# A change to a kernel

A Trainium2 kernel in raw Bass. Each change is traced through the code before it is run; then its result is given, and at the end why.

## The inputs

From the reference program:

~~~python
D_MODEL = 1024
BATCH = 1
SEQ = 512
DEPTH = 2
CHUNK = 64
Q_BLOCK = 128
N_MIXERS = 2
EPS = 1e-6
A_HEADS = 8
A_LAT = 128
IDX_HEADS = 8
IDX_DIM = 64
TOPK_MAX = 256
A_Q_COLS = A_HEADS * A_LAT
A_IN_COLS = A_Q_COLS + A_LAT + IDX_HEADS * IDX_DIM + IDX_DIM + IDX_HEADS
B_HEADS = D_MODEL // 256
B_DK = D_MODEL // B_HEADS
B_DV = 2 * B_DK
B_IN_COLS = 2 * D_MODEL + 2 * (B_HEADS * B_DV)
ROPE_BASE = 10000.0
D_FF = 2816
CONV_W = 3
N_A = (DEPTH + N_MIXERS - 1) // N_MIXERS
N_B = DEPTH // N_MIXERS
DEPTH_2 = 1
SG_WIDTH = 512
SG_GROUPS = 8
SG_GROUP_DIM = SG_WIDTH // SG_GROUPS
CHUNK_2 = 128
CV_WIDTH = 512
CV_KERNEL = 31
SB_HEADS = 8
SB_HEAD_DIM = 64
SB_WIDTH = SB_HEADS * SB_HEAD_DIM
N_BRANCH = 3
FFN_KERNEL = 3
IN_COLS = 2 * SG_WIDTH + 2 * CV_WIDTH + 3 * SB_WIDTH + N_BRANCH * D_MODEL
_drawn_inputs = setup_inputs
def setup_inputs(seed=0):
    out = dict(first_inputs(seed))
    for name, value in second_inputs(seed + 1).items():
        if name != "x":
            out[name + "_2"] = value
    return out
def setup_inputs(seed=0):
    import zlib
    import numpy as np
    out = dict(_drawn_inputs(seed))
    spreads = {}
    factors = {'a_q_g': 8.0,
     'a_k_g': 8.0,
     'b_out_g': 5.248,
     'f_conv_b': 4.351,
     'b_gate_2': 3.345,
     'sg_ln_g_2': 19.452,
     'sg_ln_b_2': 19.006,
     'cv_ln_g_2': 11.814,
     'cv_ln_b_2': 15.373,
     'q_norm_g_2': 61.638,
     'k_norm_g_2': 69.303,
     'sg_b_2': 6.705,
     'ln2_g_2': 5.458,
     'ffn_conv_b_2': 5.713}
    for name, (base, spread) in spreads.items():
        noise = np.random.default_rng([zlib.crc32(name.encode()), seed]).standard_normal(out[name].shape)
        drawn = base * np.exp(spread * noise) if base else spread * noise
        out[name] = __import__('jax').numpy.asarray(drawn.astype(out[name].dtype))
    for name, factor in factors.items():
        out[name] = (out[name] * factor).astype(out[name].dtype)
    return out
~~~

## The kernel

This version passes the check below. Parts that the changes do not touch are left out, as marked.

~~~python
from contextlib import ExitStack
import numpy as np
from itertools import chain
import concourse.bass as bass
from concourse import mybir
F = mybir.dt.float32
R = mybir.dt.float32r
I = mybir.dt.int32
ALU = mybir.AluOpType
ACT = mybir.ActivationFunctionType
AX = mybir.AxisListType
T = 512
# ... lines 13 to 66 left out
    at, out = 0, {}
# ... lines 68 to 110 left out
STATS = ["bst", "ast", "r1", "r0", "r3", "r2", "cn", "cst"]
IQ_STATS = ["iq0", "iq1", "iq2", "iq3", "ik"]
class Plan:
    def __init__(self, mem, dram, counted=None, sems=None):
# ... lines 115 to 121 left out
        self.end = counted.end if counted else {}
        self.slot = counted.slot if counted else {}
# ... lines 124 to 126 left out
    def sig(self, name, key=None, by=1):
        n = self.count[name] = self.count.get(name, 0) + by
        self.value[name, key] = n
        return (self.sems[name] if self.sems else None), by
    def at(self, name, key=None):
        return (self.sems[name], self.known[name, key]) if self.sems else (None, 1)
    def take(self, ring, n, key):
        i = self.uses[ring] = self.uses.get(ring, -1) + 1
        self.user[ring, i] = key
        self.slot[ring, key] = i % n
# ... lines 137 to 139 left out
    def slot_of(self, ring, key):
        return self.slot.get((ring, key), 0)
# ... lines 142 to 180 left out
    def ps(self, key):
        return self.m["banks"][self.slot["ps", key]]
    def ahead(self, key, early=False):
        return self.index[key] + 1 + (RING if early else LEAD)
def bank(P, e, key, hold=False):
    b = P.free[0] if P.longest_free else min(P.free, key=lambda x: (x - P.turn) % 8)
    P.free.remove(b)
    P.turn = b + 1
    prev = P.user.get(("ps", b))
    P.user["ps", b] = key
    P.slot["ps", key] = b
# ... lines 192 to 196 left out
def drop(P, key):
    P.free.append(P.slot["ps", key])
# ... lines 199 to 201 left out
        at, w = P.places[P.order[i]]
# ... lines 203 to 221 left out
def lo_to(P, e, n):
    while P.lo_n < min(n, len(P.order)):
# ... lines 224 to 227 left out
        e.tensor_tensor(lo, raw, hi.bitcast(F), ALU.subtract).then_inc(*P.sig("w_lo", i))
def unit(P, e, key, end):
    if key not in P.index:
        P.index[key] = len(P.order)
# ... lines 232 to 236 left out
    P.unit_end[i] = end
# ... lines 238 to 244 left out
def feature(P, e, key, rows, of=None, off=0, ready=None, hold=False):
# ... lines 246 to 270 left out
def stat_mm(P, e, name, n, row, src, ready, half=False, first=False):
# ... lines 272 to 277 left out
    t.then_inc(*P.sig("stat", (name, row)))
# ... lines 279 to 291 left out
def spread_mm(P, e, name, r, row, hold=False):
    b = bank(P, e, (name, "spread", row), hold)
    y = P.small(name, 4 * r)[1]
    e.wait_ge(*P.at("rstd", name))
    for j in range(4):
        l = y[:, j * r + row:j * r + row + 1].to_broadcast([128, 128])
        t = e.matmul(b[:, j * 128:(j + 1) * 128], l, P.con(C_ID), start=True, stop=True)
    t.then_inc(*P.sig("spread", (name, row)))
def act_root(P, e, name, r):
    a, y, t = P.small(name, 4 * r)
    e.wait_ge(*P.at("st", (name, 0)))
    e.activation(t, a, ACT.Sqrt).then_inc(*P.sig("root", name))
# ... lines 304 to 307 left out
def dve_rstd(P, e, name, r, n, last, norm=None):
    a, y, t = P.small(name, 4 * r)
    src = P.ps((name, "sum"))[:, 0:4 * r]
    e.wait_ge(*P.at("stat", (name, last)))
    if norm is None:
        e.tensor_scalar(a, src, 1.0 / n, EPS, ALU.mult, ALU.add).then_inc(*P.sig("st", (name, 0)))
    else:
        e.wait_ge(*P.at("norm_eps", norm))
        two = lambda v: v.rearrange("p (j r) -> p j r", j=4)
        e.scalar_tensor_tensor(two(a), two(src), 1.0 / n, P.norm_eps().unsqueeze(2).to_broadcast([128, 4, r]), ALU.mult,
                               ALU.add).then_inc(*P.sig("st", (name, 0)))
    P.end["ps", (name, "sum")] = ("st", (name, 0))
    e.wait_ge(*P.at("root", name))
    e.reciprocal(y, t).then_inc(*P.sig("st", (name, 1)))
    e.wait_ge(*P.at("st", (name, 1)))
    e.tensor_tensor(t, y, y, ALU.mult).then_inc(*P.sig("st", (name, 2)))
    e.wait_ge(*P.at("st", (name, 2)))
    e.tensor_tensor(t, t, a, ALU.mult).then_inc(*P.sig("st", (name, 3)))
    e.wait_ge(*P.at("st", (name, 3)))
    e.tensor_scalar(t, t, -0.5, 1.5, ALU.mult, ALU.add).then_inc(*P.sig("st", (name, 4)))
    e.wait_ge(*P.at("st", (name, 4)))
    e.tensor_tensor(y, y, t, ALU.mult).then_inc(*P.sig("rstd", name))
# ... lines 330 to 337 left out
    e.activation(P.H(k, 0), P.X(k), ACT.Identity, scale=P.par(ph, k)).then_inc(*P.sig("h_hi", (ph, k)))
# ... lines 339 to 346 left out
def dve_acc(P, e, ph, k):
    acc = P.m["ACC"][:, :]
    if k == 1:
        e.wait_ge(*P.at("acc0", ph))
    else:
        e.wait_ge(*P.at("acc", (ph, k - 1)))
    e.wait_ge(*P.at("sq", (ph, k)))
    e.tensor_tensor(acc, acc, P.SQ(P.slot_of("SQ", (ph, k))), ALU.add).then_inc(*P.sig("acc", (ph, k)))
    P.end["SQ", (ph, k)] = ("acc", (ph, k))
def dve_x_lo(P, e, ph, k):
    e.wait_ge(*P.at("h_hi", (ph, k)))
    e.scalar_tensor_tensor(P.H(k, 1), P.X(k), P.par(ph, k), P.H(k, 0).bitcast(F), ALU.mult, ALU.subtract).then_inc(
# ... lines 359 to 363 left out
def pe_sum(P, e, ph):
    bank(P, e, (ph, "sum"))
    stat_mm(P, e, ph, 1, 0, P.m["ACC"][:, :], ("acc", (ph, 7)), first=True)
def dve_norm(P, e, ph):
    dve_rstd(P, e, ph, 1, 1024, 0)
# ... lines 369 to 379 left out
def pe_ffn(P, e, L, ph):
    def up(g):
        for p in range(*FFN_GROUPS[g]):
            for m in (p, FT + p):
# ... lines 384 to 386 left out
                if m == 1:
                    spread_mm(P, e, ph, 1, 0)
# ... lines 389 to 399 left out
def act_ffn(P, e, L, ph, after, g_end, sc_end):
    fp = P.m["FP"]
    def up(g):
        for p in range(*FFN_GROUPS[g]):
            s = 2 * (p % 2)
            for m, slot in ((p, s), (FT + p, s + 1)):
                key = ("up", L, m)
                if p == 0 and slot == 0:
                    hi_to(P, e, P.ahead(key))
                    act_root(P, e, ph, 1)
# ... lines 410 to 415 left out
                if p >= 2:
                    e.wait_ge(*P.at(*(("mul", (L, p - 2)) if slot == s else ("g_lo", (L, p - 2)))))
                e.wait_ge(*P.at("f_u", key))
                e.activation(P.sc(slot * T), P.ps(key), ACT.Identity, bias=fp[:, 4 * m + 3:4 * m + 4],
# ... lines 420 to 441 left out
def dve_ffn(P, e, L, ph, after, sc_end):
# ... lines 443 to 446 left out
    def up(g):
        for p in range(*FFN_GROUPS[g]):
            s = 2 * (p % 2)
            for m, slot in ((p, s), (FT + p, s + 1)):
                key, c = ("up", L, m), P.sc(slot * T)
# ... lines 452 to 468 left out
            e.tensor_tensor(P.G(8192 + p % 16 * T), cb, P.G(p % 16 * T).bitcast(F), ALU.subtract).then_inc(
# ... lines 470 to 498 left out
def pe_ret(P, e):
# ... lines 500 to 505 left out
    for part in range(2):
        for z in range(2):
# ... lines 508 to 510 left out
            if (part, z) == (1, 0):
                spread_mm(P, e, "nm1", 1, 0)
    for h in range(4):
# ... lines 514 to 537 left out
        def root():
            bank(P, e, (name, "sum"))
            stat_mm(P, e, name, 1, 0, P.m["ACC"][:, :], ("acc", (name, 3)), first=True)
        def spread():
            for i in range(4):
                drop(P, ("ret", h, i))
            spread_mm(P, e, name, 1, 0, True)
# ... lines 545 to 568 left out
def act_ret(P, e, after, g_end):
# ... lines 570 to 583 left out
    for part in range(2):
        qk_casts(0, part)
        if part == 0:
            act_root(P, e, "nm1", 1)
        qk_split(0, part)
    act_scale(P, e, "nm1", r_scale(P))
    for h in range(4):
# ... lines 591 to 612 left out
        if h < 3:
            cast(("bqk", 2 * (h + 1)))
            act_root(P, e, name, 1)
            cast(("bqk", 2 * (h + 1) + 1))
        else:
            act_root(P, e, name, 1)
# ... lines 619 to 637 left out
def dve_ret(P, e, after, sc_end):
# ... lines 639 to 642 left out
    def turned(h, part):
# ... lines 644 to 659 left out
        e.tensor_tensor(r_ta(P, 0), r_ta(P, 0), r_ta(P, 1), ALU.subtract).then_inc(*P.sig("turn", (h, 2 * part)))
        e.wait_ge(*P.at("ta", (h, part, 3)))
        e.tensor_tensor(r_ta(P, 2), r_ta(P, 2), r_ta(P, 3), ALU.add).then_inc(*P.sig("turn", (h, 2 * part + 1)))
        for z in range(2):
            i = 2 * part + z
            e.wait_ge(*P.at("qk_hi", (h, i)))
            e.tensor_tensor(r_qk(P, i, 1), r_ta(P, 2 * z), r_qk(P, i, 0).bitcast(F), ALU.subtract).then_inc(
# ... lines 667 to 684 left out
    for h in range(4):
        for j in range(4):
            e.wait_ge(*P.at("v_hi", (h, j)))
            b = P.ps((("bv", h), j))
            e.tensor_tensor(r_v(P, j, 1), b, r_v(P, j, 0).bitcast(F), ALU.subtract).then_inc(*P.sig("v_lo", (h, j)))
            P.end["ps", (("bv", h), j)] = ("v_lo", (h, j))
        for j in range(4):
# ... lines 692 to 703 left out
            e.tensor_tensor(r_s(P, j, 1), P.TMP(i)[:, 0:n], r_s(P, j, 0).bitcast(F), ALU.subtract).then_inc(
# ... lines 705 to 714 left out
        dve_rstd(P, e, name, 1, 512, 0, "nm1")
# ... lines 716 to 719 left out
        def y_low(i):
            key = ("ry", h, i)
            e.wait_ge(*P.at("y_hi", (h, i)))
            e.tensor_tensor(r_y(P, h, i, 1), P.TMP(P.slot_of("TMP", key)), r_y(P, h, i, 0).bitcast(F), ALU.subtract).then_inc(
# ... lines 724 to 795 left out
    at = 0
# ... lines 797 to 804 left out
def pe_dsa(P, e):
    def stat(name, n, row, key, half, first):
        stat_mm(P, e, name, n, row, P.SQ(P.slot_of("SQ", ("d", key))), ("sq", ("d", key)), half, first)
        P.end["SQ", ("d", key)] = ("stat", (name, row))
# ... lines 809 to 816 left out
    def key_stat():
# ... lines 818 to 822 left out
        t.then_inc(*P.sig("stat", ("ik", 0)))
        P.end["SQ", ("d", ("aik",))] = ("stat", ("ik", 0))
    def query_stat(j):
        bank(P, e, (f"iq{j}", "sum"))
        stat(f"iq{j}", 2, 0, ("aiq", j), True, True)
# ... lines 828 to 846 left out
    def pair(j):
        if j == 0:
            key_stat()
        query_stat(j)
        if j == 3:
            spread_mm(P, e, "ik", 1, 0, True)
        index(j)
    P.longest_free = True
# ... lines 855 to 858 left out
    for j in range(3):
        half_feature(P, e, ("aiq", j + 1), P.hs(), lambda: pair(j))
    half_feature(P, e, ("ac",), P.hs(), lambda: pair(3))
    def keys():
        bank(P, e, ("kst", "sum"))
        stat("kst", 1, 0, ("ac",), False, True)
# ... lines 865 to 867 left out
    def first_query():
        stat("ast", 4, 0, ("aq", 0), False, True)
        spread_mm(P, e, "kst", 1, 0)
# ... lines 871 to 876 left out
    half_feature(P, e, ("aq", 2), P.hs(), lambda: stat("ast", 4, 1, ("aq", 1), False, False))
    half_feature(P, e, ("aq", 3), P.hs(), lambda: stat("ast", 4, 2, ("aq", 2), False, False))
# ... lines 879 to 891 left out
        for kt in range(qb + 1):
# ... lines 893 to 903 left out
        for kt in range(qb + 1):
# ... lines 905 to 908 left out
    for n in range(D_STEPS):
# ... lines 910 to 912 left out
        if n == 0:
            stat("ast", 4, 3, ("aq", 3), False, False)
# ... lines 915 to 919 left out
        if h:
            stat("bst", 4, h - 4, ("aq", h), False, h == 4)
# ... lines 922 to 924 left out
    P.longest_free = False
# ... lines 926 to 928 left out
def act_dsa(P, e, after):
# ... lines 930 to 934 left out
        e.activation(d_iq(P, j, 0), P.ps(u), ACT.Identity, scale=P.par("aiq")).then_inc(*P.sig("ix_hi", j))
# ... lines 936 to 949 left out
        e.activation(d_raw(P, h), P.ps(u), ACT.Identity, scale=P.par("aq")).then_inc(*P.sig("q_raw", h))
# ... lines 951 to 963 left out
    act_root(P, e, "nm0", 1)
# ... lines 965 to 967 left out
    act_root(P, e, "ik", 1)
    for j in range(3):
        act_root(P, e, f"iq{j}", 2)
# ... lines 971 to 973 left out
    act_root(P, e, "iq3", 2)
# ... lines 975 to 980 left out
    act_root(P, e, "kst", 1)
# ... lines 982 to 992 left out
    def logits(k, qb, h):
# ... lines 994 to 997 left out
        e.activation(d_pb(P, k % 4)[:, 0:n], d_ms(P, k % 2)[:, 0:n], ACT.Exp, bias=cl[:, 0:1], scale=-1.0,
# ... lines 999 to 1019 left out
    for n in range(D_STEPS):
        if n == 0:
            act_root(P, e, "ast", 4)
        if n == 11:
            act_root(P, e, "bst", 4)
# ... lines 1025 to 1034 left out
def dve_dsa(P, e, after):
    def index_low(j):
# ... lines 1037 to 1041 left out
        e.scalar_tensor_tensor(lo, src, par, hi.bitcast(F), ALU.mult, ALU.subtract).then_inc(*P.sig("ix_lo", j))
# ... lines 1043 to 1061 left out
    def weights(j):
        dve_rstd(P, e, f"iq{j}", 2, 64, 0, "nm0")
        w = P.m["SM"][:, 384:416].rearrange("p (j h) -> p j h", j=4)[:, :, 2 * j:2 * j + 2]
        e.wait_ge(*P.at("rstd", f"iq{j}"))
        e.wait_ge(*P.at("wi", 0))
        e.tensor_tensor(w, w, P.small(f"iq{j}", 8)[1].rearrange("p (j r) -> p j r", j=4), ALU.mult).then_inc(
            *P.sig("wi", j + 1))
# ... lines 1069 to 1078 left out
    def largest():
        m8 = P.m["SM"][:, 416:424]
        for qb in (2, 1, 3):
# ... lines 1082 to 1084 left out
            for it in range(D_TOPK):
                e.wait_ge(*P.at("tk", (qb, it, 1)))
                e.max(m8, src).then_inc(*P.sig("tk", (qb, it, 0)))
                e.wait_ge(*P.at("tk", (qb, it, 0)))
                e.match_replace(w, m8, src, GONE).then_inc(*P.sig("tk", (qb, it + 1, 1)))
                src = w
                if it < D_TOPK - 1:
# ... lines 1092 to 1111 left out
    for j in range(4):
        index_low(j)
        if j == 0:
            dve_rstd(P, e, "ik", 1, 64, 0, "nm0")
        weights(j)
# ... lines 1117 to 1120 left out
    dve_rstd(P, e, "kst", 1, 128, 0, "nm0")
# ... lines 1122 to 1162 left out
    def low(k, qb, h):
# ... lines 1164 to 1167 left out
        e.tensor_tensor(lo, src, hi.bitcast(F), ALU.subtract).then_inc(*P.sig("p_lo", k))
        P.end["ps", ("tn", k)] = ("p_lo", k)
    def values(k, qb, h):
# ... lines 1171 to 1175 left out
        e.tensor_tensor(lo, P.ps(("vl", qb, s)).rearrange("p (h c) -> p h c", h=4), hi.bitcast(F),
                        ALU.subtract).then_inc(*P.sig("o_lo", (qb, s)))
        P.end["ps", ("vl", qb, s)] = ("o_lo", (qb, s))
    for n in range(D_STEPS):
# ... lines 1180 to 1182 left out
        if n == 0:
            dve_rstd(P, e, "ast", 4, 128, 3, "nm0")
            negative("ast")
        if n == 11:
            dve_rstd(P, e, "bst", 4, 128, 3, "nm0")
# ... lines 1188 to 1195 left out
def pool_dsa(P, e):
    def cast(key):
        lo_to(P, e, P.ahead(key))
    def query(h):
        e.wait_ge(*P.at("q_hi", h))
        e.tensor_tensor(d_q(P, h, 1), d_raw(P, h), d_q(P, h, 0).bitcast(F), ALU.subtract).then_inc(*P.sig("q_lo", h))
# ... lines 1202 to 1207 left out
    e.tensor_tensor(d_k(P, 1), P.TMP(P.slot_of("TMP", ("k", 0))), d_k(P, 0).bitcast(F), ALU.subtract).then_inc(
# ... lines 1209 to 1211 left out
    e.tensor_tensor(d_c(P, 1), P.TMP(P.slot_of("TMP", ("ct",))), d_c(P, 0).bitcast(F), ALU.subtract).then_inc(
# ... lines 1213 to 1253 left out
def c_soft(P, hd, kt):
    return P.sc(2048 + T * hd if kt % 2 == 0 else 5120 + 384 * hd, T - 128 * kt)
def c_soft_hi(P, hd, kt):
    n = T - 128 * kt
    return P.cut("SC", 3072 + T * hd, n) if kt % 2 == 0 else P.cut("WS", 2048 + 384 * hd, n)
def c_soft_lo(P, hd, kt):
    n = T - 128 * kt
    return P.cut("SC", 4096 + T * hd, n) if kt % 2 == 0 else P.cut("SQ", T, n) if hd else P.cut("GF", T, n)
# ... lines 1262 to 1267 left out
def c_p(P, n):
    return P.SQ(0)[:, 0:n]
def c_p_lo(P, n):
    return P.cut("SQ", 0, n)
def c_p_hi(P, n):
    return P.cut("ACC", 0, n)
C_PAIRS = (0, 4, 1, 5, 2, 6, 3, 7)
C_ITEMS = [(pair, kt, hd) for pair in range(4) for kt in (3, 2, 1, 0) for hd in range(2)]
# ... lines 1276 to 1289 left out
def c_stage(n, d):
    if 0 <= n - d < len(C_ITEMS):
        pair, kt, hd = C_ITEMS[n - d]
        return n - d, pair, kt, hd, T - 128 * kt
def pe_gated(P, e):
    def conv_input(k):
# ... lines 1296 to 1299 left out
        if k == 1:
            spread_mm(P, e, "ln1", 1, 0)
# ... lines 1302 to 1327 left out
    def stat(m):
        stat_mm(P, e, "cst", 16, 2 * m, P.SQ(P.slot_of("SQ", ("c", m))), ("sq", ("c", m)), True, m == 0)
        P.end["SQ", ("c", m)] = ("stat", ("cst", 2 * m))
    for m in range(8):
        feature(P, e, ("cqk", m), P.hs())
        if m:
            stat(m - 1)
# ... lines 1335 to 1338 left out
        e.matmul(o, one, P.m["ACC"][:, :], start=True, stop=True).then_inc(*P.sig("c_mean"))
        drop(P, ("conv",))
    def deviation():
        bank(P, e, ("cn", "sum"))
        stat_mm(P, e, "cn", 1, 0, P.m["ACC"][:, :], ("acc", ("cn", 3)), first=True)
    toks = tokens(P, e, "cv", [("cv", u) for u in range(4)])
    next(toks)
    stat(7)
    drop(P, ("cst", "sum"))
    next(toks)
    rows_mm(P, e, "cst", 16)
    mean()
    next(toks)
    def pair(i):
        for m in C_PAIRS[2 * i:2 * i + 2]:
            if m == 0:
                e.wait_ge(*P.at("halves"))
            half_spread_mm(P, e, "cst", 2 * m, c_halves(P), [c_rows(P, lo) for lo in range(2)])
    pair(0)
    next(toks)
    next(toks, None)
    deviation()
    pair(1)
    def logits(n):
        heads = []
        for k, pr, kt, hd, w in (c_stage(n, 0), c_stage(n + 1, 0)):
            p, keys = slice(64 * hd, 64 * hd + 64), slice(128 * kt, 128 * kt + 128)
            heads.append((bank(P, e, ("az", k), True)[:, 0:w], [c_kk(P, pr, lo)[p, keys] for lo in range(2)],
                          [c_qq(P, pr, lo)[p, 128 * kt:T] for lo in range(2)]))
        if kt == 3:
            e.wait_ge(*P.at("cq_lo", pr))
            e.wait_ge(*P.at("cq_lo", 4 + pr))
        for kl, ql in ((0, 0), (0, 1), (1, 0)):
            for z, kk, qq in heads:
                e.matmul(z, kk[kl], qq[ql], start=kl + ql == 0, stop=False)
        for hd, (z, _, _) in enumerate(heads):
            e.matmul(z[:, 0:128], P.m["CR"][:, 128:256], P.m["CR"][:, 0:128], start=False, stop=True).then_inc(
                *P.sig("az", n + hd))
    def attend(n):
        if it := c_stage(n, 3):
            k, pr, kt, hd, w = it
            o = (bank(P, e, ("pv", (pr, hd)), True) if kt == 3 else P.ps(("pv", (pr, hd))))[:, 128 * kt:T]
            if k < 8 and hd == 0:
                e.wait_ge(*P.at("vv_lo", kt))
            e.wait_ge(*P.at("p_split", (k, 1)))
            for first, vl, p in ((kt == 3, 0, c_p_hi(P, w)), (False, 0, c_p_lo(P, w)), (False, 1, c_p_hi(P, w))):
                t = e.matmul(o, c_vv(P, kt, vl)[:, 128 * pr:128 * pr + 128], p, start=first, stop=True,
                             skip_group_check=True)
            t.then_inc(*P.sig("pv", k))
        if it := c_stage(n, 2):
            k, pr, kt, hd, w = it
            z = P.ps(("az", k))
            if kt < 3:
                for part in (c_soft_hi(P, hd, kt + 1), c_soft_lo(P, hd, kt + 1)):
                    e.matmul(z[:, 128:w], c_sums(P, 1), part, start=False, stop=True, skip_group_check=True)
            e.wait_ge(*P.at("v_lo", k))
            for part in (c_soft_hi(P, hd, kt), c_soft_lo(P, hd, kt)):
                t = e.matmul(z[:, 0:w], c_sums(P, 0), part, start=False, stop=True, skip_group_check=True)
            t.then_inc(*P.sig("a_tri", k))
            drop(P, ("az", k))
        if n % 2 == 0 and n < len(C_ITEMS):
            logits(n)
        if (it := c_stage(n, 3)) and it[2] == 0:
            drop(P, ("pv", (it[1], it[3])))
# ... lines 1403 to 1410 stand in the diff
            attend(n)
        if place[0] in early:
            early[place[0]]()
        place[0] += 1
    for bi, acts, low in ((0, c_ya, "ya_lo"), (1, c_cc, "cc_lo"), (2, c_qq, "o_split")):
        for mp in range(4):
            for m in (2 * mp, 2 * mp + 1):
                half_feature(P, e, ("gate", bi, m), P.hs(), lambda: slot(bi))
                slot(bi)
            for z in range(2):
                if bi == 2 and mp + z == 0:
                    e.wait_ge(*P.at("o_split", (3, 1)))
                feature(P, e, ("y", bi, mp, z), [(acts(P, k, 0), acts(P, k, 1)) for k in range(4)], of=("y", bi, mp),
                        off=4 * z, ready=(lambda k: [(low, k)]) if bi < 2 and mp + z == 0 else None)
                slot(bi)
    P.longest_free = False
    for m in range(8):
        feature(P, e, ("wo2", m), [(c_mg(P, k, 0), c_mg(P, k, 1)) for k in range(8)],
                ready=(lambda k: [("mg_lo", k)]) if m == 0 else None)
def half_feature(P, e, key, rows, mid, at=4):
    for n, _ in enumerate(half_steps(P, e, key, rows, at)):
        if n == 0:
            mid()
def half_steps(P, e, key, rows, *cuts):
    o = bank(P, e, key, True)
    wh, wl = unit(P, e, key, ("feat", key))
    for n, (rh, rl) in enumerate(rows):
        if n in cuts:
            yield
        w = slice(128 * n, 128 * n + 128)
        t = mm3(e, o, wh[:, w], wl[:, w], rh, rl, n == 0, n == len(rows) - 1)
    t.then_inc(*P.sig("feat", key))
    drop(P, key)
    yield
def c_scale(P):
    return P.GF(0)
def act_gated(P, e, after):
    def cast(key, early=False):
        hi_to(P, e, P.ahead(key, early))
    def sigmoid(k):
        e.wait_ge(*P.at("c_gin", k))
        pre = c_pre(P, k % 2)[:, 30:542]
        e.activation(pre, pre, ACT.Sigmoid).then_inc(*P.sig("c_sig", k))
    act_root(P, e, "ln1", 1)
    cast(("cp", 0))
    cast(("cgl", 0))
    cast(("cp", 1))
    act_scale(P, e, "ln1", c_scale(P))
    sigmoid(0)
    cast(("cgl", 1))
# ... lines 1461 to 1474 left out
        if j == 0:
            cast(("su", 1))
    for j in range(4):
        e.wait_ge(*P.at("sv_norm", j))
        e.activation(c_qq(P, j, 0), c_gt(P, j), ACT.Copy).then_inc(*P.sig("sv_hi", j))
    for m in range(4):
        e.wait_ge(*P.at("su_in", m))
        e.wait_ge(*P.at("sv_lo", m))
        e.activation(c_gt(P, m), P.ps(("su", m)), ACT.Gelu_apprx_tanh).then_inc(*P.sig("su_gelu", m))
        P.end["ps", ("su", m)] = ("su_gelu", m)
        cast(("su", m + 2) if m < 2 else ("cp", 2) if m == 2 else ("cgl", 2))
    for m in range(4):
        e.wait_ge(*P.at("sg_mul", m))
        e.activation(c_ya(P, m, 0), P.TMP(P.slot_of("TMP", ("sg", m))), ACT.Copy).then_inc(*P.sig("ya_hi", m))
    cast(("cp", 3))
    sigmoid(2)
    cast(("cgl", 3))
    sigmoid(3)
    for m in range(8):
        if m == 6:
            e.preload_act_table_set("sqrt_and_others")
        key = ("cqk", m)
        cast(key)
        if m == 0:
            for ev in (("ya_lo", 3), ("sv_lo", 3), ("sw_lo", None)):
                e.wait_ge(*P.at(*ev))
        e.wait_ge(*P.at("feat", key))
        e.activation(P.X(m), P.ps(key), ACT.Copy).then_inc(*P.sig("cq_raw", m))
        act_square(P, e, ("c", m), P.ps(key), ("feat", key))
        P.end["ps", key] = ("sq", ("c", m))
    cast(("cv", 0))
    cast(("cv", 1))
    act_root(P, e, "cst", 16)
    e.wait_ge(*P.at("rows_mm", "cst"))
    e.activation(c_rows(P, 0), P.ps(("cst", "rows"))[0:16, :], ACT.Copy).then_inc(*P.sig("halves", "rows"))
    def pair(i):
        for m in C_PAIRS[2 * i:2 * i + 2]:
            e.wait_ge(*P.at("cq_n", m))
            e.activation(c_qq(P, m, 0) if m < 4 else c_kk(P, m - 4, 0), P.X(m), ACT.Copy).then_inc(*P.sig("cq_hi", m))
    def squares():
        for k in range(4):
            e.wait_ge(*P.at("c_centred", k))
            if k == 0:
                e.activation(P.m["ACC"][:, :], P.sc(0), ACT.Square).then_inc(*P.sig("acc0", "cn"))
            else:
                act_square(P, e, ("cn", k), P.sc(k * T), ("c_centred", k))
    cast(("cv", 2))
    squares()
    pair(0)
    cast(("cv", 3))
# ... lines 1525 to 1543 stand in the diff
            if k % 2 == 0:
                if k >= 2:
                    e.wait_ge(*P.at("v_lo", k - 2))
                e.wait_ge(*P.at("az", k))
                e.activation(u, P.ps(("az", k))[:, 0:w], ACT.Abs).then_inc(*P.sig("a_abs", k))
            e.wait_ge(*P.at("a_abs" if k % 2 == 0 else "a_abs_dve", k))
# ... lines 1550 to 1562 stand in the diff
                e.wait_ge(*P.at("a_tri", k - 2))
            e.wait_ge(*P.at("a_sp", (k, 1) if kt < 3 else k))
            e.activation(c_soft_hi(P, hd, kt), c_soft(P, hd, kt), ACT.Copy).then_inc(*P.sig("v_hi", k))
        if it := c_stage(n, 3):
            k, pr, kt, hd, w = it
            if kt == 0:
                p = slice(64 * hd, 64 * hd + 64)
                e.wait_ge(*P.at("pv", k))
# ... lines 1571 to 1582 stand in the diff
        place[0] += 1
    for bi in range(3):
        for mp in range(4):
            for m in (2 * mp, 2 * mp + 1):
                cast(("gate", bi, m))
                slot(bi)
                slot(bi)
            for z in range(2):
                m = 2 * mp + z
                e.wait_ge(*P.at("gate_in", (bi, m)))
# ... lines 1593 to 1600 stand in the diff
                    m = 2 * mp + z
                    e.wait_ge(*P.at("ma", (2, m)))
                    if m == 4:
                        e.wait_ge(*P.at("feat", ("y", 0, 3, 1)))
                    e.activation(c_mg(P, m, 0), P.X(m), ACT.Copy).then_inc(*P.sig("mg_hi", m))
    for m in range(8):
        key = ("wo2", m)
        cast(key)
        act_x(P, e, after, m, ("x", key))
def dve_gated(P, e, after, sc_end):
    dve_norm(P, e, "ln1")
    for ev in sc_end:
        e.wait_ge(*P.at(*ev))
    for i in range(2):
        e.memset(c_pre(P, i)[:, 0:30], 0.0).then_inc(*P.sig("c_zero", i))
    given = set()
    def taps():
        for k in range(4):
            while k not in given:
                yield
            p, c = c_pre(P, k % 2), c_conv(P)
            e.wait_ge(*P.at("c_pre", k))
            e.wait_ge(*P.at("c_zero", k % 2))
            if k:
                e.wait_ge(*P.at("tap", (k - 1, 0)))
            e.tensor_scalar(c, p[:, 30:542], P.par("cvw", 30 * 4 + k), P.par("cvb", k), ALU.mult, ALU.add).then_inc(
                *P.sig("tap", (k, 30)))
            for j in range(29, -1, -1):
                e.wait_ge(*P.at("tap", (k, j + 1)))
                e.scalar_tensor_tensor(c if j else P.sc(k * T), p[:, j:j + T], P.par("cvw", j * 4 + k), c, ALU.mult,
                                       ALU.add).then_inc(*P.sig("tap", (k, j)))
                yield
            if k:
                e.wait_ge(*P.at("tap", (k, 0)))
                if k > 1:
                    e.wait_ge(*P.at("tap", ("sum", k - 1)))
                acc = P.m["ACC"][:, :]
                e.tensor_tensor(acc, acc if k > 1 else P.sc(0), P.sc(k * T), ALU.add).then_inc(*P.sig("tap", ("sum", k)))
    conv = taps()
    def tick(n):
        for _ in range(n):
            next(conv, None)
    def conv_input(k):
        pre = c_pre(P, k % 2)[:, 30:542]
        if k == 0:
            e.wait_ge(*P.at("scale", "ln1"))
        if k >= 2:
            e.wait_ge(*P.at("tap", (k - 2, 0)))
        e.wait_ge(*P.at("feat", ("cgl", k)))
        e.tensor_tensor(pre, P.ps(("cgl", k)), c_scale(P), ALU.mult).then_inc(*P.sig("c_gin", k))
        P.end["ps", ("cgl", k)] = ("c_gin", k)
# ... lines 1652 to 1673 left out
    for j in range(4):
# ... lines 1675 to 1680 left out
        e.scalar_tensor_tensor(o, o, ag[:, 0:1], c_sg(P, 0, T), ALU.subtract, ALU.mult).then_inc(
# ... lines 1682 to 1697 left out
                src = P.ps(("gtg", m, z))[64 * p:64 * p + 64, :].rearrange("p (c g t) -> p c g t", c=2, g=2)[:, :, p, :]
                bias = c_sg(P, 2 * T + 128 * m, 128)[64 * p:64 * p + 64, :].unsqueeze(1).to_broadcast([64, 2, 128])
                dst = tmp[64 * p:64 * p + 64, 256 * z:256 * z + 256].rearrange("p (c t) -> p c t", c=2)
                e.tensor_tensor(dst, src, bias, ALU.add).then_inc(*P.sig("sg_bias", (m, z, p)))
            P.end["ps", ("gtg", m, z)] = ("sg_bias", (m, z, 1))
        e.wait_ge(*P.at("sg_bias", (m, 1, 1)))
        e.wait_ge(*P.at("su_gelu", m))
        e.tensor_tensor(tmp, tmp, c_gt(P, m), ALU.mult).then_inc(*P.sig("sg_mul", m))
        P.end["TMP", ("sg", m)] = ("ya_lo", m)
    conv_input(2)
    while ("tap", (1, 0)) not in P.value:
        tick(1)
    conv_input(3)
    tick(124)
    dve_rstd(P, e, "cst", 16, 64, 14, "ln1")
    e.wait_ge(*P.at("halves", "rows"))
    e.tensor_tensor(c_rows(P, 1), P.ps(("cst", "rows"))[0:16, :], c_rows(P, 0).bitcast(F), ALU.subtract).then_inc(
        *P.sig("rows_lo"))
    P.end["ps", ("cst", "rows")] = ("rows_lo", None)
    def pair(i):
        for m in C_PAIRS[2 * i:2 * i + 2]:
            o = P.X(m)
            e.wait_ge(*P.at("spread", ("cst", 2 * m)))
            e.wait_ge(*P.at("cq_raw", m))
            e.scalar_tensor_tensor(o, o, P.par("qn" if m < 4 else "kn"), P.ps(("cst", "spread", 2 * m)), ALU.mult,
                                   ALU.mult).then_inc(*P.sig("cq_n", m))
            P.end["ps", ("cst", "spread", 2 * m)] = ("cq_n", m)
    def centre():
        e.wait_ge(*P.at("c_mean"))
        for k in range(4):
            c = P.sc(k * T)
            e.scalar_tensor_tensor(c, P.ps(("cmean",)), -1.0 / 512, c, ALU.mult, ALU.add).then_inc(
                *P.sig("c_centred", k))
        P.end["ps", ("cmean",)] = ("c_centred", 3)
        P.end["ps", ("conv",)] = ("tap", (3, 0))
    def sums():
        for k in range(1, 4):
            dve_acc(P, e, "cn", k)
    def normed():
        e.wait_ge(*P.at("spread", ("cn", 0)))
        for k in range(4):
            c = P.sc(k * T)
            e.scalar_tensor_tensor(c, c, P.par("cvg", k), P.ps(("cn", "spread", 0)), ALU.mult, ALU.mult).then_inc(
                *P.sig("c_normed", k))
        P.end["ps", ("cn", "spread", 0)] = ("c_normed", 3)
    centre()
    sums()
    pair(0)
    for j in range(4):
        e.wait_ge(*P.at("vv_hi", j))
# ... lines 1748 to 1759 stand in the diff
            if k % 2:
                if k >= 2:
                    e.wait_ge(*P.at("v_lo", k - 2))
                e.wait_ge(*P.at("az", k))
                e.tensor_scalar(u.bitcast(I), z.bitcast(I), 0x7fffffff, None, ALU.bitwise_and).then_inc(
                    *P.sig("a_abs_dve", k))
            e.wait_ge(*P.at("a_ln", k))
            e.scalar_tensor_tensor(u, z, 0.0, u, ALU.max, ALU.add).then_inc(*P.sig("a_sp", k))
# ... lines 1768 to 1782 stand in the diff
                e.wait_ge(*P.at("a_tri", k - 2))
            e.wait_ge(*P.at("v_hi", k))
            e.tensor_tensor(c_soft_lo(P, hd, kt), c_soft(P, hd, kt), c_soft_hi(P, hd, kt).bitcast(F),
                            ALU.subtract).then_inc(*P.sig("v_lo", k))
        if it := c_stage(n, 3):
            k, pr, kt, hd, w = it
            if kt == 0:
                p = slice(64 * hd, 64 * hd + 64)
                e.wait_ge(*P.at("o_hi2", (pr, hd)))
                e.tensor_tensor(c_qq(P, pr, 1)[p, :], P.ps(("pv", (pr, hd)))[p, :], c_qq(P, pr, 0)[p, :].bitcast(F),
# ... lines 1793 to 1801 stand in the diff
                slot(bi)
                key = ("gate", bi, m)
                e.wait_ge(*P.at("feat", key))
                if bi + mp == 0:
                    e.wait_ge(*P.at("ya_lo", 2 + m))
                else:
                    e.wait_ge(*P.at("gy", (bi, m - 2) if mp else (bi - 1, 6 + m)))
                e.tensor_tensor(P.TMP(m % 2), P.ps(key), c_scale(P), ALU.mult).then_inc(*P.sig("gate_in", (bi, m)))
                P.end["ps", key] = ("gate_in", (bi, m))
                slot(bi)
            for z in range(2):
                m = 2 * mp + z
                g, key = P.TMP(z), ("y", bi, mp, z)
                e.wait_ge(*P.at("gate_sig", (bi, m)))
                e.wait_ge(*P.at("feat", key))
                if bi == 0:
                    e.wait_ge(*P.at("cq_lo", m))
                    e.tensor_tensor(P.X(m), g, P.ps(key), ALU.mult).then_inc(*P.sig("gy", (0, m)))
                    P.end["ps", key] = ("gy", (0, m))
                else:
                    e.tensor_tensor(P.ps(key), g, P.ps(key), ALU.mult).then_inc(*P.sig("gy", (bi, m)))
# ... lines 1823 to 1829 stand in the diff
        dve_add_x(P, e, ("wo2", m), m, (f"x_in{m}", 8 + m))
        if m:
            dve_x(P, e, after, m - 1)
    dve_x(P, e, after, 7)
def pool_gated(P, e):
    def cast(key, early=False):
        lo_to(P, e, P.ahead(key, early))
    for key in (("cp", 0), ("cgl", 0), ("cp", 1), ("cgl", 1)):
        cast(key)
    s3 = c_sg(P, 3 * T + 128, 1024).rearrange("p (g c) -> p g c", g=8)
    tri = c_sg(P, 3 * T, 128).unsqueeze(1).to_broadcast([128, 8, 128])
    e.wait_ge(*P.at("sg"))
    e.tensor_tensor(s3, s3, tri, ALU.mult).then_inc(*P.sig("sw"))
    for u in range(4):
        cast(("sv", u))
    e.wait_ge(*P.at("sw_hi"))
    e.tensor_tensor(P.G(13312, 1024), c_sg(P, 3 * T + 128, 1024), P.G(12288, 1024).bitcast(F), ALU.subtract).then_inc(
        *P.sig("sw_lo"))
    cast(("su", 0))
    cast(("su", 1))
    for j in range(4):
        e.wait_ge(*P.at("sv_hi", j))
        e.tensor_tensor(c_qq(P, j, 1), c_gt(P, j), c_qq(P, j, 0).bitcast(F), ALU.subtract).then_inc(*P.sig("sv_lo", j))
    for key in (("su", 2), ("su", 3), ("cp", 2), ("cgl", 2)):
        cast(key)
    for m in range(4):
        e.wait_ge(*P.at("ya_hi", m))
        e.tensor_tensor(c_ya(P, m, 1), P.TMP(P.slot_of("TMP", ("sg", m))), c_ya(P, m, 0).bitcast(F),
                        ALU.subtract).then_inc(*P.sig("ya_lo", m))
    for key in [("cp", 3), ("cgl", 3)] + [("cqk", m) for m in range(8)] + [("cv", u) for u in range(3)]:
        cast(key)
    def pair(i):
        for m in C_PAIRS[2 * i:2 * i + 2]:
            hi, lo = (c_qq(P, m, z) if m < 4 else c_kk(P, m - 4, z) for z in range(2))
            e.wait_ge(*P.at("cq_hi", m))
            e.tensor_tensor(lo, P.X(m), hi.bitcast(F), ALU.subtract).then_inc(*P.sig("cq_lo", m))
    pair(0)
    cast(("cv", 3))
    pair(1)
    cast(("gate", 0, 0))
    pair(2)
    pair(3)
    for bi in range(3):
        for mp in range(4):
            cast(("gate", bi, 2 * mp))
            cast(("gate", bi, 2 * mp + 1))
            cast(("y", bi, mp))
            if (bi, mp) == (0, 0):
                for k in range(4):
                    e.wait_ge(*P.at("cc_hi", k))
                    e.tensor_tensor(c_cc(P, k, 1), P.sc(k * T), c_cc(P, k, 0).bitcast(F), ALU.subtract).then_inc(
                        *P.sig("cc_lo", k))
            if bi == 2:
                for z in range(2):
                    m = 2 * mp + z
                    e.wait_ge(*P.at("mg_hi", m))
                    e.tensor_tensor(c_mg(P, m, 1), P.X(m), c_mg(P, m, 0).bitcast(F), ALU.subtract).then_inc(
# ... lines 1887 to 1896 left out
def act_program(P, e):
# ... lines 1898 to 1914 left out
    act_ffn(P, e, 2, "ln2", None, ("feat", ("wo2", 7)), [("cc_lo", 3), ("a_tri", 31)])
def dve_program(P, e):
# ... lines 1917 to 1929 left out
    dve_ffn(P, e, 2, "ln2", None, [("cc_lo", 3), ("a_tri", 31)])
# ... lines 1931 to 1939 left out
def sp_program(P, e):
# ... lines 1941 to 1944 left out
    def weights(key, more=1):
        load_to(P, e, P.index.get(key, 0) + more)
# ... lines 1947 to 1953 left out
    weights(("aiq", 1))
    e.wait_ge(*P.at("ix_lo", 4))
    e.dma_start(P.G(13312, 1024)[64:128, :].bitcast(F), P.G(13312, 1024)[0:64, :].bitcast(F)).then_inc(*P.sig("ik_copy", None, 16))
    weights(("aout", 7))
    fp(0, [])
    e.dma_start(P.m["WS"][:, 2816:3072], P.d["con"][:, NCON:NCON + 256]).then_inc(*P.sig("con", "sums", 16))
    weights(("dn", 0, 2, 6))
    e.wait_ge(*P.at("g_lo", (0, FT - 1)))
    e.dma_start(P.sc(0, 1024), P.d["rot"][:, 0:1024]).then_inc(*P.sig("rot", None, 16))
    for h in range(4):
        weights(("bqk", 2 * h + 9) if h == 0 else ("bout", h - 1, 0))
        e.wait_ge(*P.at(*(("decay", (h - 1, 3)) if h else ("g_lo", (0, FT - 1)))))
        e.dma_start(P.sc(1024), P.d["rot"][:, 1024 + T * h:1024 + T * (h + 1)]).then_inc(*P.sig("dec", h, 16))
    weights(("bout", 3, 1))
    fp(1, [("conv", ("up", 0, 2 * FT - 1))])
    weights(("cgl", 1))
# ... lines 1970 to 1978 left out
    weights(("y", 2, 3), 1 + LEAD)
    for m in range(8):
        if m == 6:
            weights(("wo2", 3))
        e.wait_ge(*P.at("mg_lo", m))
        e.dma_start(P.X(m), xs[:, m * T:(m + 1) * T]).then_inc(*P.sig(f"x_in{m}", 8 + m, 16))
    weights(("wo2", 7))
    fp(2, [("conv", ("up", 1, 2 * FT - 1))])
    weights(("dn", 2, 2, 7))
# ... lines 1988 to 1991 left out
def program(nc, x, w, par, fp, con, rot, sg, out):
    dram = {"x": x, "w": w, "par": par, "fp": [fp[L] for L in range(3)], "con": con, "rot": rot, "sg": sg, "out": out,
            "xs": nc.dram_tensor("xs", (128, 8 * T), F, kind="Internal").ap()}
    with ExitStack() as ctx:
        mem = {}
        for name, n, dt in (("H", 8192, R), ("G", 16384, R), ("GF", 5120, F), ("WH", RING * NXW, R), ("WL", RING * NXW, R),
                            ("WS", RING * NXW, F), ("X", 8 * T, F), ("SC", 5888, F), ("TMP", 2 * T, F), ("SQ", 2 * T, F),
                            ("ACC", T, F), ("CR", 256, R), ("PAR", NPAR, F), ("FP", FPN, F), ("CON", NCON, F),
                            ("SM", 508, F)):
# ... lines 2001 to 2004 left out
        mem["banks"] = [ctx.enter_context(nc.psum_tensor(f"ps{i}", [128, T], F))[:, :] for i in range(8)]
# ... lines 2006 to 2009 left out
        P = Plan(mem, dram, counted, sems)
# ... lines 2011 to 2021 left out
        at, n = places[key]
# ... lines 2023 to 2052 left out
def kernel(**inputs):
# ... lines 2054 to 2057 left out
    args = {k: nc.dram_tensor("in_" + k, a.shape, F, kind="ExternalInput").ap() for k, a in arrays.items()}
    out = nc.dram_tensor("out", (1024, T), F, kind="ExternalOutput").ap()
# ... lines 2060 to 2062 left out
~~~

## The check

Each version is built for the chip and then run in the instruction-level simulator with its race detector on. The run must end, and the outputs must be finite and agree with the reference within bounds. A version can fail by a data race, a semaphore race, a deadlock, NaN or inf, wrong values, a read of memory that it has not written, or a refusal by the build. The simulator fills memory that was never written with NaN and refuses most reads of bytes that still belong to an earlier tile. The race detector takes semaphore waits and drains, with what follows from them, as order. Queue order serves between TensorE's matmuls and transposes, except in the row-tile case below; on another engine it does not order a compute instruction's write after an earlier compute instruction's read, whatever the distance. It also counts as data races, when nothing orders them, two engines on one PSUM bank and 32-partition quadrant, reads included; two matmuls from different row tiles of one tiling mode into one bank and quadrant; and two Pool instructions in which different Q7 cores both read or both write the same 16 partitions, the cores being counted from each operand's start partition. A wait on an engine's compute instruction covers its earlier compute instructions. Most reads of SBUF or PSUM bytes last written under another tensor's name are refused, padding included.

## Change 1, to the kernel above

~~~diff
--- before.py
+++ after.py
@@ -1403,8 +1403,8 @@
     P.longest_free = True
     slots, place = iter(C_SLOT), [0]
     def last_rows():
+        spread_mm(P, e, "cn", 1, 0)
         pair(2)
-        spread_mm(P, e, "cn", 1, 0)
     early = {0: last_rows, 1: lambda: pair(3)}
     def slot(bi):
         if bi < 2 and (n := next(slots)) is not None:
@@ -1525,19 +1525,29 @@
     for j in range(4):
         e.wait_ge(*P.at("tok", ("cv", 3, j)))
         e.activation(c_vv(P, j, 0), P.ps(("cv", j)), ACT.Identity, scale=P.root(j)).then_inc(*P.sig("vv_hi", j))
+    act_root(P, e, "cn", 1)
     pair(1)
-    act_root(P, e, "cn", 1)
     cast(("gate", 0, 0))
-    pair(2)
-    pair(3)
     def silus():
         for k in range(4):
             e.wait_ge(*P.at("c_normed", k))
             e.activation(P.sc(k * T), P.sc(k * T), ACT.Silu, bias=P.par("cvlb", k)).then_inc(*P.sig("c_silu", k))
             e.wait_ge(*P.at("c_silu", k))
             e.activation(c_cc(P, k, 0), P.sc(k * T), ACT.Copy).then_inc(*P.sig("cc_hi", k))
+    pair(2)
+    pair(3)
     early = {1: silus}
-    def attend(n):
+    def weights(n):
+        if it := c_stage(n, 2):
+            k, pr, kt, hd, w = it
+            if k == 0:
+                e.wait_ge(*P.at("acc", ("cn", 3)))
+            e.wait_ge(*P.at("a_tri", k))
+            e.activation(c_p(P, w), P.ps(("az", k))[:, 0:w], ACT.Exp).then_inc(*P.sig("a_exp", k))
+            P.end["ps", ("az", k)] = ("a_exp", k)
+    def attend(n, late):
+        if late:
+            weights(n)
         if it := c_stage(n, 1):
             k, pr, kt, hd, w = it
             u = c_soft(P, hd, kt)
@@ -1550,13 +1560,8 @@
             e.activation(u, u, ACT.Exp, scale=-1.0).then_inc(*P.sig("a_e", k))
             e.wait_ge(*P.at("a_e", k))
             e.activation(u, u, ACT.Ln, bias=1.0).then_inc(*P.sig("a_ln", k))
-        if it := c_stage(n, 2):
-            k, pr, kt, hd, w = it
-            if k == 0:
-                e.wait_ge(*P.at("acc", ("cn", 3)))
-            e.wait_ge(*P.at("a_tri", k))
-            e.activation(c_p(P, w), P.ps(("az", k))[:, 0:w], ACT.Exp).then_inc(*P.sig("a_exp", k))
-            P.end["ps", ("az", k)] = ("a_exp", k)
+        if not late:
+            weights(n)
         if it := c_stage(n, 1):
             k, pr, kt, hd, w = it
             if k >= 2:
@@ -1571,12 +1576,12 @@
                 e.activation(c_qq(P, pr, 0)[p, :], P.ps(("pv", (pr, hd)))[p, :], ACT.Copy).then_inc(
                     *P.sig("o_hi2", (pr, hd)))
     slots, away, place = iter(C_SLOT), [True], [0]
-    def slot(bi):
+    def slot(bi, late=False):
         if bi < 2 and (n := next(slots)) is not None:
             if away[0]:
                 e.preload_act_table_set("natural_log_exp_and_others")
                 away[0] = False
-            attend(n)
+            attend(n, late)
         if place[0] in early:
             away[0] = True
             early[place[0]]()
@@ -1593,8 +1598,8 @@
                 e.activation(P.TMP(z), P.TMP(z), ACT.Sigmoid, bias=P.par("bgate", 8 * bi + m)).then_inc(
                     *P.sig("gate_sig", (bi, m)))
             away[0] = True
+            slot(bi, True)
             cast(("y", bi, mp))
-            slot(bi)
             slot(bi)
             if bi == 2:
                 for z in range(2):
@@ -1748,12 +1753,24 @@
         e.scalar_tensor_tensor(c_vv(P, j, 1), P.ps(("cv", j)), P.root(j), c_vv(P, j, 0).bitcast(F), ALU.mult,
                                ALU.subtract).then_inc(*P.sig("vv_lo", j))
         P.end["ps", ("cv", j)] = ("vv_lo", j)
+    dve_rstd(P, e, "cn", 1, 512, 0)
     pair(1)
-    dve_rstd(P, e, "cn", 1, 512, 0)
+    normed()
     pair(2)
-    normed()
     pair(3)
-    def attend(n):
+    def weights(n):
+        if it := c_stage(n, 2):
+            k, pr, kt, hd, w = it
+            if k == 0:
+                e.wait_ge(*P.at("stat", ("cn", 0)))
+            e.wait_ge(*P.at("a_exp", k))
+            e.tensor_copy(c_p_hi(P, w), c_p(P, w)).then_inc(*P.sig("p_split", (k, 0)))
+            e.wait_ge(*P.at("p_split", (k, 0)))
+            e.tensor_tensor(c_p_lo(P, w), c_p(P, w), c_p_hi(P, w).bitcast(F), ALU.subtract).then_inc(
+                *P.sig("p_split", (k, 1)))
+    def attend(n, late):
+        if late:
+            weights(n)
         if it := c_stage(n, 1):
             k, pr, kt, hd, w = it
             z, u = P.ps(("az", k))[:, 0:w], c_soft(P, hd, kt)
@@ -1768,15 +1785,8 @@
             if kt < 3:
                 e.wait_ge(*P.at("a_sp", k))
                 e.tensor_tensor(u[:, 128:w], u[:, 128:w], c_soft(P, hd, kt + 1), ALU.add).then_inc(*P.sig("a_sp", (k, 1)))
-        if it := c_stage(n, 2):
-            k, pr, kt, hd, w = it
-            if k == 0:
-                e.wait_ge(*P.at("stat", ("cn", 0)))
-            e.wait_ge(*P.at("a_exp", k))
-            e.tensor_copy(c_p_hi(P, w), c_p(P, w)).then_inc(*P.sig("p_split", (k, 0)))
-            e.wait_ge(*P.at("p_split", (k, 0)))
-            e.tensor_tensor(c_p_lo(P, w), c_p(P, w), c_p_hi(P, w).bitcast(F), ALU.subtract).then_inc(
-                *P.sig("p_split", (k, 1)))
+        if not late:
+            weights(n)
         if it := c_stage(n, 1):
             k, pr, kt, hd, w = it
             if k >= 2:
@@ -1793,9 +1803,9 @@
                                 ALU.subtract).then_inc(*P.sig("o_split", (pr, hd)))
                 P.end["ps", ("pv", (pr, hd))] = ("o_split", (pr, hd))
     slots = iter(C_SLOT)
-    def slot(bi):
+    def slot(bi, late=False):
         if bi < 2 and (n := next(slots)) is not None:
-            attend(n)
+            attend(n, late)
     for bi in range(3):
         for mp in range(4):
             for m in (2 * mp, 2 * mp + 1):
@@ -1823,7 +1833,7 @@
                     e.wait_ge(*P.at("gy", (bi, m)))
                     e.tensor_tensor(P.X(m), P.X(m), P.ps(key), ALU.add).then_inc(*P.sig("ma", (bi, m)))
                     P.end["ps", key] = ("ma", (bi, m))
-                slot(bi)
+                slot(bi, z == 0)
     for m in range(8):
         if m == 0:
             e.wait_ge(*P.at("x_in0", 8))
~~~

### Trace

1. Hunks in order.
 - PE `last_rows`: the `cn` spread moves ahead of `pair(2)` (two half-spreads, `cst` rows for m=2 and m=6). It touches bank choice and semaphore `spread`.
 - ACT prologue: `act_root("cn")` moves ahead of `pair(1)`. The definition of `silus` moves above `pair(2)`, but it still runs at place 1.
 - ACT `attend`: the Exp block becomes `weights(n)`, run before stage 1 when `late`, otherwise at its old point. It touches SQ bytes (`c_p`), the `az` banks and `a_exp`.
 - ACT `slot` gains `late`. The fifth slot of each `(bi, mp)` is late and now precedes `cast(("y", bi, mp))`, which touches the weight ring.
 - DVE prologue: `dve_rstd("cn")` moves ahead of `pair(1)`, and `normed()` moves ahead of `pair(2)`.
 - DVE `attend`: the `p_split` block becomes `weights(n)`; it is late at `z == 0`, touching SQ, ACC and `p_split`.

2. Prologue, `cn` root. Could the early `act_root` wait on something behind ACT itself? ACT waits `st (cn,0)`. DVE gives it after `stat (cn,0)`, from PE `deviation()`, which stands before PE `pair(1)`. `deviation` waits `acc (cn,3)`. DVE gives that in `sums()`, fed by ACT `squares()`, and both stand earlier. The four `cv` token banks are consumed by `vv_hi` (ACT) and `vv_lo` (DVE), again before the moved lines. DVE then waits `root`, which ACT issues before its `pair(1)`. ACT `pair(1)` waits `cq_n`, issued by DVE after `dve_rstd`. The order is the same on both engines, so no cycle forms.

3. Bank of `("cn","sum")`: its end is `st (cn,0)`, emitted as soon as DVE reaches it. If PE `pair(1)` draws that bank, the end arrives without needing `pair(1)`. Prior users of the `deviation` bank can be `pair(0)` spreads, `cmean`, `conv` or `cv`, all released by DVE lines before `dve_rstd`. Closed.

4. `normed()` before `pair(2)`. DVE waits `spread (cn,0)`, issued by PE at place 0, in the middle of `gate (0,0)`. What does PE need to get there?
 - The gate weights: ACT `cast(("gate", 0, 0))` follows `pair(1)` and precedes `pair(2)`. Pool casts the gate after its own `pair(1)`. Neither needs `normed` or DVE `pair(2)`.
 - `attend` at place 0: the first n is 0 at the earliest; stages 2 and 3 are empty there and `logits(0)` waits `cq_lo` 0 and 4, from Pool `pair(0)`. The lines of `C_SLOT` are left out, but its values are unchanged.
 - `spread_mm` waits `rstd cn`, which precedes DVE `pair(1)`.
 
 A bank drawn for the `cn` spread was last used by something released in DVE `pair(1)` or before, since no `pair(2)` spread exists yet. PE and DVE are swapped together. With the old PE order, a `pair(2)` spread would precede the `cn` one and could still be drained later, since it needs only earlier releases. No cycle.

5. After the swap, `pair(2)` or `pair(3)` may draw the bank of `("cn","spread",0)`. Its end is `("c_normed", 3)`, issued by DVE before its `pair(2)`. The wait is met. PE `pair(3)` at place 1 may draw `pair(2)` banks, whose ends are `cq_n` from DVE `pair(2)`; good.

6. `normed` writes `P.sc(k*T)` earlier. Readers of the old values are the ACT squares. The chain is `sq` (or `acc0` for k=0), `acc (cn,3)`, `stat`, `st`, `rstd`, `spread`, then `normed`. All are waits, so the WAR is ordered. `centre` writes are covered through `c_centred`, which the squares waited on. `silus` still waits `c_normed`.

7. SM bytes of `cn`: could the earlier `dve_rstd` overwrite something `pair(1)` on PE reads? The layout of `small` and `c_rows` is left out. PE `pair(3)` reads the same `c_halves` and `c_rows`, and it already ran after `dve_rstd cn` in the passing order (DVE `pair(1)`, then rstd, then the `cn` spread). An overlap would already have spoiled it.

8. Slot alignment. Per `(bi, mp)` PE has 2+2+2 slots, ACT 2+2+2, DVE 2+2+2. The fifth is late on ACT (`slot(bi, True)`) and on DVE (`z == 0`). Both therefore call `weights(n)` first for the same n, and each item runs exactly once.

9. Late order, middle trip n=10. ACT `weights` waits `a_tri 8`. PE `attend(10)` first waits `p_split (7,1)`, given in DVE `attend(9)`, then `v_lo 8`, given in DVE `attend(9)` stage 1. PE gives `a_tri 8`; ACT writes `a_exp 8`; DVE splits item 8; then stage 1 of item 9 runs on both. Odd 9 takes `a_abs_dve` from DVE, which is past its `weights`, whose only cross wait `a_exp 8` precedes in ACT. For an even stage-1 item ACT does Abs itself, waiting `v_lo` of k-2 from an earlier attend. No cycle. First trip k=0 keeps `acc (cn,3)` and `stat (cn,0)`. Last trip k=31 has n=33 with stage 1 empty.

10. Single buffer `c_p` (SQ 0..w), split in place into `c_p_lo`, with hi in ACC. Does the Exp of item 8 overwrite item 7 while it is read? `a_tri 8` follows the `pv 7` matmuls on TensorE, which complete in program order by the Trainium skill's PSUM page, and PE had waited `p_split (7,1)`. So both DVE and PE reads of item 7 are done. DVE's ACC write is behind `a_exp 8`, hence behind the same point. Closed by `e.wait_ge(*P.at("a_tri", k))`, retained in `weights`.

11. PSUM collisions: Exp reads bank `az 8`; DVE in stage 1 reads `az 9`. Both items' banks are held until `drop` after their `a_tri`, and reuse waits `a_exp`. DVE's last read of `az 8`, `a_sp 8`, precedes `v_lo 8`. ACT's Exp comes after PE. Clean.

12. `c_soft` reuse: item k overwrites the buffer of k-4, also read by the sum of k-2. The wait on `v_lo (k-2)` remains. The hi/lo halves keep `a_tri (k-2)`. Moving `weights` forward only strengthens the position of stage 1.

13. The moved cast is the sharp place. ACT now waits `a_tri` in the fifth slot before `cast(("y", bi, mp))`, while PE reaches that slot only after feature `("y", bi, mp, 0)`, which needs those weights. Is `y` cast earlier? `cast(("gate", bi, 2*mp+1))` reaches `P.index[key] + 1 + LEAD`, an exclusive bound as in `while P.lo_n < min(n, ...)`. The `y` unit is the next index, so it is covered if `LEAD` is at least 1. The value is left out, yet `weights(("y", 2, 3), 1 + LEAD)` overrides a default `more=1`, which would be pointless for 0. Pool's lo casts follow the same bound. Then PE runs `y` z=0 without the moved cast.

14. The remainder of that slot: the bank for `y` z=0 was last used by a gate (`gate_in`), a `cst` spread (`cq_n`), an earlier `az`, `pv` or `y`, all released by earlier DVE or ACT lines. For bi=1, `cc_lo` comes from Pool at (0,0), long before. The delayed cast serves units after `y`, which PE needs only after this slot. Closed.

15. Semaphores: each moved increment stays on its engine (`spread` PE, `root` ACT, `st`/`rstd` DVE), and values are recounted from code order, so no new incrementer appears.

16. Weighing: no fault was found. The riskiest new access is the ACT wait on `a_tri` ahead of the `y` cast, closed by the look-ahead of `cast(("gate", bi, m))` through `1 + LEAD`. A `LEAD` of 0 would deadlock there, which the printed use makes unlikely. The forecast is a pass.

Verdict before the run: it passes the check (chance of passing: 90 in 100).

### Result

The version failed with a data race.

~~~text
PsumBankConflict: PSUM bank conflict (core 0): PE WRITE(ps1) and the earlier Activation READ(ps1) both use PSUM bank 1, partitions 0-31, and nothing orders them: the earlier instruction is Activation instruction #860 and engine PE is only synchronized with Activation instructions through #859.
Prior Instruction I-13353 : ACT Activation wait:S[s_az]>=5 out=[dt.float32@SC_set+5120:[[5888, 128], [1, 384]]] in=[dt.float32@ps1_set:[[512, 128], [1, 384]], 0, 1, 0] func=ActivationFunctionType.Abs  update:S[s_a_abs]++1
Current Instruction I-7990 :  PE Matmult out=[dt.float32@ps1_set+128:[[512, 128], [1, 256]]] in=[dt.float32r@SC_cut_51_set+3072:[[5888, 128], [1, 256]], dt.float32r@WS_cut_50_set+2944:[[3072, 128], [1, 128]]] start_tensor_calc=False stop_tensor_calc=True tile_size=(128, 128) tile_position=(0, 0) 
~~~

## Trying a fix

PE's current instruction is in its attend(6), stage 2: item 4 (pair 0, kt 1, hd 0, w 384) adds rows of kt 2 into z[:,128:384], hence ps1+128, 256 wide, moving SC 3072. ACT's prior instruction #860 is item 4's Abs, az>=5, 384 wide. PE issues that matmul before its wait for v_lo 4; the only nearby DVE wait is p_split (3,1). Formerly DVE's attend(5) gave a_sp 4, which follows a_ln 4 and the Abs, before p_split (3,1). The late call of weights(5) puts p_split (3,1) before stage 1 of item 4. PE must know that ACT and DVE have finished reading z. v_lo k supplies both, and PE waits for it a few lines later anyway. Moving it up mends every item with kt below 3; the other az and pv accesses keep their own waits.

~~~diff
--- before.py
+++ after.py
@@ -1389,8 +1389,8 @@
             k, pr, kt, hd, w = it
             z = P.ps(("az", k))
+            e.wait_ge(*P.at("v_lo", k))
             if kt < 3:
                 for part in (c_soft_hi(P, hd, kt + 1), c_soft_lo(P, hd, kt + 1)):
                     e.matmul(z[:, 128:w], c_sums(P, 1), part, start=False, stop=True, skip_group_check=True)
-            e.wait_ge(*P.at("v_lo", k))
             for part in (c_soft_hi(P, hd, kt), c_soft_lo(P, hd, kt)):
                 t = e.matmul(z[:, 0:w], c_sums(P, 0), part, start=False, stop=True, skip_group_check=True)
~~~

v_lo k follows v_hi k on ACT and a_sp k on DVE, so Abs and both DVE reads of the bank precede the first added matmul. No signal lies between the wait's old and new places, and v_lo k needs a_tri only of k-2, so no deadlock or changed count arises. The remaining risk is a second unordered access hidden by the first, perhaps in a left-out layout; the printed buffers appear covered by a_tri, v_lo and a_exp. Chance of passing: 90 in 100.

The patched version passed the check.

The pass confirms the moved wait. The patched version was not run on a chip. It cures the fault but orders more than needed: `a_sp k` would suffice, so the suffix sums lose their overlap with the hi/lo split. That `weights(5)` is late was inferred; `C_SLOT` is left out. "v_lo k needs a_tri only of k-2" is false: `weights` puts `a_tri` of k-1 first. "both DVE reads" fits odd items; even ones have one.

## Why change 1 failed

The deciding rule, from the check and the Trainium skill's PSUM page, is that two engines on one bank and quadrant need an order. Before the change, `p_split (k-1, 1)` came after `a_sp k` and gave it. A chip could be harmed: accesses that overlap in time bring an error and wrong reads, by that page. By the code, an early sum also changes `z` before softplus reads it (not run).

The trace in hindsight. Step 9 fell short. "PE `attend(10)` first waits `p_split (7,1)` ..., then `v_lo 8`" is true of item 8, but item 8 has kt 3, the one kind without the two matmuls printed between those waits under `if kt < 3:`. Taken as the general case, it passes over them. The step looked only for cycles and never asked what `p_split (k-1, 1)` had been covering.

Step 11 then declared the banks "Clean". It covered Exp after PE's writes, DVE's last read before `v_lo 8`, and bank reuse, but not PE's write into the bank that stage 1 was still reading. Listing every access to `P.ps(("az", k))` in PE `attend`, with the last wait before it, would have shown this from the printed code.

Step 12's "only strengthens the position of stage 1" is false as a general claim: stage 1 now comes after the signal that PE relied on. Step 16's "no fault was found", with the `y` cast as the riskiest place, falls with these. The pass of the patched version, whose only edit moves one wait, bears out the conclusion of the deadlock steps that no cycle forms.

To carry over. When a change moves an increment earlier on its engine, list what ran before it in the old order and find each access on the waiting engine that relied on that wait to cover it, including instructions issued between two waits.
